# Two-layer trunk: mLSTM/retention hybrid, SSD mixer, two squared-ReLU MLPs, RMS norms

A Trainium2 kernel in Tile, and a series of changes to it. Each change is traced through the code, then its result is given.

The residual `h`, eight chunks of 128 tokens, stays in SBUF throughout; before each sublayer `norm_to_u` normalises it, transposes it on TensorE and stores it as an F32R high part `uh` and low part `ul`. Weights arrive by DMA on the sync queue into `raw` tiles, are split into high and low F32R tiles by ScalarE and VectorE, and are multiplied as three products accumulated in one PSUM bank. `hybrid` walks four head pairs in the order 2, 3, 0, 1, `ssd` walks eight groups with a convolution and a chunked state recurrence, and `mlp` walks sixteen blocks of 256 hidden units. PSUM is divided into four `mm` and four `sc` slots, and SBUF pools reuse slots by tag, several with one or two slots. Tile orders the engines from the tiles each instruction reads and writes, and a tile waits for a slot of its tag until an earlier holder's readers are done.

## The inputs

The reference program's inputs, by name, type and shape:

~~~text
x: float32 [1, 1024, 1024]
norm_mix_w: float32 [2, 1024]
norm_mlp_w: float32 [2, 1024]
hyb_w_in: float32 [1, 1024, 3080]
mlstm_i_bias: float32 [1, 4]
mlstm_f_bias: float32 [1, 4]
mlstm_norm_w: float32 [1, 512]
ret_norm_w: float32 [1, 512]
hyb_w_out: float32 [1, 1024, 1024]
ssd_w_in: float32 [1, 1024, 6176]
ssd_conv_w: float32 [1, 4, 4096]
ssd_conv_b: float32 [1, 4096]
ssd_dt_bias: float32 [1, 32]
ssd_a_log: float32 [1, 32]
ssd_d: float32 [1, 32]
ssd_norm_w: float32 [1, 2048]
ssd_w_out: float32 [1, 2048, 1024]
mlp_w1: float32 [2, 1024, 4096]
mlp_w2: float32 [2, 4096, 1024]
final_norm_w: float32 [1024]
~~~

## The kernel

This version passes the check below.

~~~python
import math
from contextlib import ExitStack
import concourse.bass as bass
import concourse.tile as tile
from concourse import mybir
from concourse.masks import make_identity
F32 = mybir.dt.float32
F32R = mybir.dt.float32r
AF = mybir.ActivationFunctionType
ALU = mybir.AluOpType
P = 128
T = 1024
D = 1024
FF = 4096
NCH = T // P
HALF = 512
CPH = HALF // P
NEG = -1.0e30
class Trunk:
    def __init__(self, ctx, tc):
        self.tc = tc
        self.nc = tc.nc
        def pool(name, bufs, **kw):
            return ctx.enter_context(tc.tile_pool(name=name, bufs=bufs, **kw))
        self.per = pool("per", 1)
        self.wsp = pool("wsp", 1)
        self.sm = pool("sm", 4)
        self.mm = pool("mm", 4, space=bass.MemoryType.PSUM)
        self.sc = pool("sc", 4, space=bass.MemoryType.PSUM)
        nc = self.nc
        self.h = self.per.tile([P, NCH, D], F32, name="h")
        self.uh = self.per.tile([P, 8, T], F32R, name="uh")
        self.ul = self.per.tile([P, 8, T], F32R, name="ul")
        self.ident = self.per.tile([P, P], F32, name="ident")
        make_identity(nc, self.ident)
        self.mhalf = self.per.tile([P, 16], F32, name="mhalf")
        nc.vector.memset(self.mhalf, -0.5)
    def load(self, src):
        raw = self.wsp.tile([P] + list(src.shape[1:]), F32, name="raw", tag="raw", bufs=3)
        self.nc.sync.dma_start(raw, src)
        return raw
    def load_in(self, w, c0):
        return self.load(w[:, c0 : c0 + P].rearrange("(k p) m -> p k m", p=P))
    def load_out(self, w, r0):
        return [self.load(w[r0 + kk * P : r0 + (kk + 1) * P, :]) for kk in range(2)]
    def split(self, raw, hi, lo):
        self.nc.scalar.copy(hi, raw)
        self.nc.vector.tensor_sub(lo, raw, hi.bitcast(F32))
        return hi, lo
    def in_tiles(self):
        return [self.wsp.tile([P, 8, P], F32R, name=n, tag=n, bufs=2) for n in ("inhi", "inlo")]
    def split_in(self, raw):
        return self.split(raw, *self.in_tiles())
    def split_out(self, raws, pool=None):
        pool = pool or self.wsp
        return [
            self.split(
                raw,
                *(pool.tile([P, D], F32R, name=f"{n}{kk}", tag=f"{n}{kk}", bufs=1) for n in ("outhi", "outlo")),
            )
            for kk, raw in enumerate(raws)
        ]
    def split_few(self, cols):
        hi, lo = self.in_tiles()
        self.nc.vector.memset(hi.bitcast(F32), 0.0)
        self.nc.vector.memset(lo.bitcast(F32), 0.0)
        for src, c in cols:
            self.split(src, *(t[:, :, c : c + src.shape[2]] for t in (hi, lo)))
        return hi, lo
    def proj_in(self, w, half):
        hi, lo = w
        ps = self.mm.tile([P, HALF], F32, name="mmps", tag="mm")
        s = slice(half * HALF, (half + 1) * HALF)
        for k in range(8):
            for i, (a, u) in enumerate(((hi, self.uh), (hi, self.ul), (lo, self.uh))):
                self.nc.tensor.matmul(
                    ps, a[:, k], u[:, k, s], start=(k == 0 and i == 0), stop=(k == 7 and i == 2)
                )
        return ps
    def hid_tiles(self, pool):
        return [
            [
                pool.tile([P, HALF], F32R, name=f"hid{x}{kk}", tag=f"hid{x}{kk}")
                for kk in range(2)
            ]
            for x in range(2)
        ]
    def proj_out(self, hid, ws, c, evac):
        hh, hl = hid
        s = slice((c % CPH) * P, (c % CPH + 1) * P)
        for hf in range(2):
            n = slice(hf * HALF, (hf + 1) * HALF)
            ps = self.mm.tile([P, HALF], F32, name="mmps", tag="mm")
            for kk in range(2):
                hi, lo = ws[kk]
                for i, (a, w) in enumerate(((hh[kk], hi), (hh[kk], lo), (hl[kk], hi))):
                    self.nc.tensor.matmul(
                        ps, a[:, s], w[:, n], start=(kk == 0 and i == 0), stop=(kk == 1 and i == 2)
                    )
            evac(ps, c, n)
    def add_to_h(self, ps, c, n):
        self.nc.vector.tensor_add(self.h[:, c, n], self.h[:, c, n], ps)
    def rsqrt(self, x, n, scale, eps, tag):
        nc = self.nc
        v = self.sm.tile([P, n], F32, name="v" + tag, tag="v" + tag)
        nc.vector.tensor_scalar(v, x, scale, eps, op0=ALU.mult, op1=ALU.add)
        r = self.sm.tile([P, n], F32, name="r" + tag, tag="r" + tag)
        nc.gpsimd.tensor_tensor(r, v, self.mhalf[:, :n], op=ALU.pow)
        return r
    def load_norm_w(self, pool, w):
        wb = pool.tile([P, D], F32, name="wb", tag="wb", bufs=1)
        self.nc.sync.dma_start(wb, w.partition_broadcast(P))
        return wb
    def norm_chunk(self, pool, c, wb):
        nc = self.nc
        un = pool.tile([P, D], F32, name="un", tag="un")
        ss = self.sm.tile([P, 1], F32, name="ss", tag="ss")
        nc.scalar.activation(un, self.h[:, c], AF.Square, accum_out=ss)
        r = self.rsqrt(ss, 1, 1.0 / D, 1e-6, "n")
        nc.vector.scalar_tensor_tensor(un, self.h[:, c], r, wb, op0=ALU.mult, op1=ALU.mult)
        return un
    def norm_to_u(self, w):
        nc = self.nc
        with self.tc.tile_pool(name="norm", bufs=3) as pool:
            wb = self.load_norm_w(pool, w)
            for c in range(NCH):
                un = self.norm_chunk(pool, c, wb)
                for q in range(2):
                    pt = self.sc.tile([P, 4, P], F32, name="scps", tag="sc")
                    for j in range(4):
                        k = q * 4 + j
                        nc.tensor.transpose(pt[:, j], un[:, k * P : (k + 1) * P], self.ident)
                    s = (slice(None), slice(q * 4, q * 4 + 4), slice(c * P, (c + 1) * P))
                    nc.scalar.copy(self.uh[s], pt)
                    nc.vector.tensor_sub(self.ul[s], pt, self.uh[s].bitcast(F32))
    def mlp(self, w1, w2):
        nc = self.nc
        nb = FF // 256
        with ExitStack() as ctx:
            tmp = ctx.enter_context(self.tc.tile_pool(name="mlp", bufs=2))
            hp = [ctx.enter_context(self.tc.tile_pool(name=f"mlph{j}", bufs=2)) for j in range(2)]
            wp = [self.wsp, ctx.enter_context(self.tc.tile_pool(name="mlpw", bufs=1))]
            def hidden(b):
                raw1 = [self.load_in(w1, b * 256 + m * P) for m in range(2)]
                raw2 = self.load_out(w2, b * 256)
                hid = [self.hid_tiles(hp[b % 2]) for half in range(2)]
                for m in range(2):
                    w = self.split_in(raw1[m])
                    for half in range(2):
                        ps = self.proj_in(w, half)
                        r = tmp.tile([P, HALF], F32, name="relu", tag="relu")
                        nc.scalar.activation(r, ps, AF.Relu)
                        q = tmp.tile([P, HALF], F32, name="sq", tag="sq")
                        nc.vector.tensor_mul(q, r, r)
                        hi, lo = hid[half][0][m], hid[half][1][m]
                        nc.scalar.activation(hi, r, AF.Square)
                        nc.vector.tensor_sub(lo, q, hi.bitcast(F32))
                return hid, self.split_out(raw2, wp[b % 2])
            def output(blocks, half):
                for c in range(half * CPH, (half + 1) * CPH):
                    for hid, ws in blocks:
                        self.proj_out(hid[half], ws, c, self.add_to_h)
            for b in range(nb - 2):
                blk = hidden(b)
                for half in range(2):
                    output([blk], half)
            blocks = [hidden(b) for b in (nb - 2, nb - 1)]
            for half in range(2):
                output(blocks, half)
    def half_softplus_neg_abs(self, t, x):
        nc = self.nc
        e, d, s, s2, p = t(), t(), t(), t(), t()
        nc.vector.scalar_tensor_tensor(d, x, -1.0, x, op0=ALU.mult, op1=ALU.max)
        nc.scalar.activation(e, d, AF.Exp, scale=-1.0)
        nc.vector.tensor_scalar_add(d, e, 2.0)
        nc.vector.reciprocal(d, d)
        nc.vector.tensor_mul(s, e, d)
        nc.vector.tensor_mul(s2, s, s)
        nc.vector.tensor_scalar_mul(p, s2, 1.0 / 15.0)
        for i in (13, 11, 9, 7, 5, 3):
            nc.vector.scalar_tensor_tensor(p, p, 1.0 / i, s2, op0=ALU.add, op1=ALU.mult)
        nc.vector.scalar_tensor_tensor(p, p, 1.0, s, op0=ALU.add, op1=ALU.mult)
        return p, [e, d, s, s2]
    def hybrid(self, w_in, i_bias, f_bias, m_norm_w, r_norm_w, w_out, consts, rope):
        nc, tc = self.nc, self.tc
        with ExitStack() as ctx:
            one = ctx.enter_context(tc.tile_pool(name="hy1", bufs=1))
            two = ctx.enter_context(tc.tile_pool(name="hy2", bufs=2))
            act = ctx.enter_context(tc.tile_pool(name="hyact", bufs=8))
            C = one.tile([P, consts.shape[1]], F32, name="hyc")
            nc.sync.dma_start(C, consts)
            mneg = C[:, 0:128]
            perm = C[:, 128:256]
            decay = C[:, 256:768].rearrange("p (h t) -> p h t", h=4)
            wq = C[:, 768:1024].rearrange("p (x t) -> p x t", x=2)
            wk_ret = C[:, 1024:1028]
            cdec = C[:, 1028:1030]
            nwr = one.tile([8, P], F32, name="hnwr")
            nc.sync.dma_start(nwr[0:4], m_norm_w.rearrange("(h p) -> h p", p=P))
            nc.sync.dma_start(nwr[4:8], r_norm_w.rearrange("(h p) -> h p", p=P))
            tp = self.sc.tile([P, HALF], F32, name="scps", tag="sc")
            nc.tensor.transpose(tp[:, 0:8], nwr, self.ident[0:8, 0:8])
            nw = one.tile([P, 8], F32, name="hnw")
            nc.vector.tensor_scalar_mul(nw, tp[:, 0:8], 0.5)
            rp = two.tile([P, 2, T], F32, name="rope", tag="wide", bufs=1)
            nc.sync.dma_start(rp, rope)
            nat = None
            for pair in (2, 3, 0, 1):
                ml = pair < 2
                p2 = pair % 2
                if pair == 3:
                    nat, sc_d, nmu_d = self.gates(one, two, act, w_in, i_bias, f_bias)
                base = (0, 256, 512, 1032) if ml else (1544, 1800, 2056, 2568)
                cols = (
                    [base[x] + p2 * P for x in (0, 1)]
                    + [base[2] + p2 * 256 + x * P for x in (0, 1)]
                    + [base[3] + p2 * 256 + x * P for x in (0, 1)]
                )
                tiles = []
                for j in range(4):
                    w = self.split_in(self.load_in(w_in, cols[j]))
                    t2 = []
                    for half in range(2):
                        ps = self.proj_in(w, half)
                        t = act.tile([P, HALF], F32, name=f"hact{half}", tag=f"hact{half}")
                        s = slice(half * HALF, (half + 1) * HALF)
                        if j < 2 and not ml:
                            raw_t = two.tile([P, HALF], F32, name="rraw", tag="hrow")
                            nc.scalar.copy(raw_t, ps)
                            pp = self.sc.tile([P, HALF], F32, name="scps", tag="sc")
                            nc.tensor.matmul(pp, perm, raw_t, start=True, stop=True)
                            nc.vector.tensor_mul(t, pp, rp[:, 1, s])
                            nc.vector.tensor_mul(raw_t, raw_t, rp[:, 0, s])
                            nc.vector.tensor_add(t, t, raw_t)
                        elif j == 0:
                            nc.scalar.mul(t, ps, 0.125)
                        else:
                            nc.scalar.copy(t, ps)
                        t2.append(t)
                    tiles.append(t2)
                qT, kT, v0, v1 = tiles
                if ml:
                    nm = two.tile([P, 2, T], F32, name="nm", tag="wide", bufs=1)
                    for j in range(2):
                        nc.sync.dma_start(
                            nm[:, j], nmu_d[pair * 2 + j].partition_broadcast(P)
                        )
                    for j in range(2):
                        x = nm[:, j].rearrange("p (c t) -> p c t", t=P)
                        nc.vector.tensor_add(
                            x, x, mneg.unsqueeze(1).broadcast_to([P, NCH, P])
                        )
                W = P + 1 if ml else P
                state = None
                nums = []
                for half in range(2):
                    num = two.tile([P, CPH, 2, P + 1], F32, name="num", tag="num")
                    nums.append(num)
                    if ml:
                        scb = two.tile([P, HALF], F32, name="scb", tag="hrow")
                        for j in range(2):
                            nc.sync.dma_start(
                                scb[j * 64 : (j + 1) * 64],
                                sc_d[pair * 2 + j, half * HALF : (half + 1) * HALF].partition_broadcast(64),
                            )
                    for cc in range(CPH):
                        c = half * CPH + cc
                        s = slice(cc * P, (cc + 1) * P)
                        tr = self.sc.tile([P, 4, P], F32, name="scps", tag="sc")
                        for j, src in enumerate((kT, v0, v1)):
                            nc.tensor.transpose(tr[:, j], src[half][:, s], self.ident)
                        va = two.tile([P, 2, P + 1], F32, name="va", tag="va")
                        nc.scalar.copy(va[:, :, 0:P], tr[:, 1:3])
                        if ml:
                            nc.gpsimd.memset(va[:, :, P : P + 1], 1.0)
                        kw = two.tile([P, 2, 64], F32, name="kw", tag="kw")
                        if ml:
                            wkc = nat[:, 1, pair * 2 : pair * 2 + 2, c : c + 1]
                        else:
                            wkc = wk_ret[:, p2 * 2 : p2 * 2 + 2].unsqueeze(2)
                        nc.vector.tensor_mul(
                            kw,
                            tr[:, 0].rearrange("p (h d) -> p h d", h=2),
                            wkc.broadcast_to([P, 2, 64]),
                        )
                        bank = [
                            self.sc.tile([P, HALF], F32, name="scps", tag="sc") for _ in range(2)
                        ]
                        for j in range(2):
                            r = slice(j * 64, (j + 1) * 64)
                            nc.tensor.matmul(
                                bank[j][:, 0:P], kT[half][r, s], qT[half][r, s], start=True, stop=True
                            )
                        pt = two.tile([P, 2, P], F32, name="pt", tag="pt")
                        for j in range(2):
                            if ml:
                                hd = pair * 2 + j
                                nc.scalar.activation(
                                    pt[:, j],
                                    nm[:, j, c * P : (c + 1) * P],
                                    AF.Exp,
                                    bias=nat[:, 0, hd, c : c + 1],
                                )
                                nc.vector.tensor_mul(pt[:, j], pt[:, j], bank[j][:, 0:P])
                            else:
                                nc.vector.tensor_mul(
                                    pt[:, j], decay[:, p2 * 2 + j], bank[j][:, 0:P]
                                )
                        if c > 0:
                            qs = two.tile([P, P], F32, name="qs", tag="qs")
                            nc.vector.tensor_mul(
                                qs,
                                qT[half][:, s],
                                scb[:, s] if ml else wq[:, p2],
                            )
                        for j in range(2):
                            r = slice(j * 64, (j + 1) * 64)
                            av = bank[j][:, P : P + W]
                            nc.tensor.matmul(
                                av, pt[:, j], va[:, j, 0:W], start=True, stop=(c == 0)
                            )
                            if c > 0:
                                nc.tensor.matmul(
                                    av, qs[r], state[r, 0:W], start=False, stop=True
                                )
                            nc.scalar.copy(num[:, cc, j, 0:W], av)
                        if c < NCH - 1:
                            dc = self.sc.tile([P, HALF], F32, name="scps", tag="sc")
                            for j in range(2):
                                r = slice(j * 64, (j + 1) * 64)
                                nc.tensor.matmul(
                                    dc[r, 0:W], kw[:, j], va[:, j, 0:W], start=True, stop=True
                                )
                            new = two.tile([P, P + 1], F32, name="state", tag="state")
                            if c == 0:
                                nc.vector.tensor_copy(new[:, 0:W], dc[:, 0:W])
                            else:
                                nc.vector.scalar_tensor_tensor(
                                    new[:, 0:W],
                                    state[:, 0:W],
                                    scb[:, cc * P + P - 1 : cc * P + P] if ml else cdec[:, p2 : p2 + 1],
                                    dc[:, 0:W],
                                    op0=ALU.mult,
                                    op1=ALU.add,
                                )
                            state = new
                    self.headnorm(two, num, nat, pair, half, ml)
                gs = []
                for j in range(2):
                    w = self.split_in(self.load_in(w_in, cols[4 + j]))
                    t2 = []
                    for half in range(2):
                        ps = self.proj_in(w, half)
                        t = act.tile([P, HALF], F32, name="hgate", tag="hgate", bufs=4)
                        nc.scalar.activation(t, ps, AF.Tanh, scale=0.5)
                        if ml:
                            hd = pair * 2 + j
                            nc.vector.tensor_scalar(
                                t, t, 1.0, nw[:, hd : hd + 1], op0=ALU.add, op1=ALU.mult
                            )
                        else:
                            nc.vector.scalar_tensor_tensor(t, t, 1.0, ps, op0=ALU.add, op1=ALU.mult)
                        t2.append(t)
                    gs.append(t2)
                ws = self.split_out(self.load_out(w_out, pair * 256))
                for half in range(2):
                    num = nums[half]
                    hid = self.hid_tiles(one)
                    for j in range(2):
                        ht = self.sc.tile([P, HALF], F32, name="scps", tag="sc")
                        for cc in range(CPH):
                            nc.tensor.transpose(
                                ht[:, cc * P : (cc + 1) * P], num[:, cc, j, 0:P], self.ident
                            )
                        gt = gs[j][half]
                        hd = 4 + p2 * 2 + j
                        if ml:
                            nc.vector.tensor_mul(gt, gt, ht)
                        else:
                            nc.vector.scalar_tensor_tensor(
                                gt, gt, nw[:, hd : hd + 1], ht, op0=ALU.mult, op1=ALU.mult
                            )
                        nc.scalar.copy(hid[0][j], gt)
                        nc.vector.tensor_sub(hid[1][j], gt, hid[0][j].bitcast(F32))
                    for cc in range(CPH):
                        self.proj_out(hid, ws, half * CPH + cc, self.add_to_h)
    def gates(self, one, two, act, w_in, i_bias, f_bias):
        nc, tc = self.nc, self.tc
        raw = one.tile([P, 8, 8], F32, name="graw")
        nc.sync.dma_start(raw, w_in[:, 1024:1032].rearrange("(k p) m -> p k m", p=P))
        w = self.split_few([(raw[:, :, 0:4], 0), (raw[:, :, 4:8], 32)])
        bias = one.tile([64, 1], F32, name="gbias")
        nc.sync.dma_start(bias[0:4], i_bias.unsqueeze(1))
        nc.sync.dma_start(bias[32:36], f_bias.unsqueeze(1))
        free = []
        def t():
            if not free:
                pack = two.tile([P, CPH, 2, P + 1], F32, name="num", tag="num")
                free.extend(pack[0:32, j // 2, j % 2, 0:P] for j in range(8))
            return free.pop(0)
        ig, fg = t(), t()
        for half in range(2):
            ps = self.proj_in(w, half)
            rows = act.tile([P, HALF], F32, name="hgate", tag="hgate", bufs=4)
            for x, dst in ((0, ig), (32, fg)):
                nc.scalar.activation(
                    rows[x : x + 4], ps[x : x + 4], AF.Identity, bias=bias[x : x + 4]
                )
                for h in range(4):
                    o = h * 8 + half * 4
                    nc.sync.dma_start(
                        dst[o : o + 4], rows[x + h : x + h + 1].rearrange("o (c t) -> o c t", t=P)
                    )
        p, spare = self.half_softplus_neg_abs(t, fg)
        free.extend(spare)
        b, e, mx, mu, ones = t(), t(), t(), t(), t()
        nc.vector.memset(ones, 1.0)
        nc.vector.tensor_scalar_min(fg, fg, 0.0)
        nc.vector.scalar_tensor_tensor(fg, p, -2.0, fg, op0=ALU.mult, op1=ALU.add)
        nc.vector.tensor_tensor_scan(b, ones, fg, 0.0, op0=ALU.mult, op1=ALU.add)
        nc.vector.tensor_sub(e, ig, b)
        nc.vector.tensor_tensor_scan(mx, e, e, -3.0e38, op0=ALU.max, op1=ALU.max)
        last = one.tile([32, 2], F32, name="glast")
        nc.vector.tensor_copy(last[:, 0:1], b[:, P - 1 : P])
        nc.vector.tensor_copy(last[:, 1:2], mx[:, P - 1 : P])
        lastr = one.tile([4, 8, 2], F32, name="glastr")
        for h in range(4):
            nc.sync.dma_start(lastr[h : h + 1], last[h * 8 : (h + 1) * 8])
        mrow = one.tile([4, 9], F32, name="gmrow")
        nc.vector.memset(mrow[:, 0:1], 0.0)
        nc.vector.tensor_tensor_scan(
            mrow[:, 1:9], lastr[:, :, 1], lastr[:, :, 0], 0.0, op0=ALU.max, op1=ALU.add
        )
        mprev = one.tile([32, 1], F32, name="gmprev")
        for h in range(4):
            nc.sync.dma_start(mprev[h * 8 : (h + 1) * 8], mrow[h : h + 1, 0:8])
        nc.vector.tensor_scalar(mu, mx, mprev, None, op0=ALU.max)
        nmu, scl, wk, en = t(), t(), t(), t()
        nc.vector.tensor_scalar_mul(nmu, mu, -1.0)
        nc.scalar.activation(scl, nmu, AF.Exp, bias=mprev)
        nc.scalar.activation(wk, e, AF.Exp, bias=nmu[:, P - 1 : P])
        nc.vector.tensor_add(b, b, mu)
        nc.scalar.activation(en, b, AF.Exp, scale=-1.0)
        nmu_d = tc.dram_tile([4, T], F32, name="nmu_d")
        sc_d = tc.dram_tile([4, T], F32, name="sc_d")
        for dst, src in ((nmu_d, nmu), (sc_d, scl)):
            nc.sync.dma_start(dst.rearrange("h (c t) -> (h c) t", t=P), src)
        nat = one.tile([P, 3, 4, NCH], F32, name="gnat")
        tp = self.sc.tile([P, 3, 32], F32, name="scps", tag="sc", padded_shape=[P, 16, 32])
        for j, src in enumerate((e, wk, en)):
            nc.tensor.transpose(tp[:, j], src, self.ident[0:32, 0:32])
        nc.vector.tensor_copy(nat.rearrange("p j h c -> p j (h c)"), tp)
        return nat, sc_d, nmu_d
    def headnorm(self, pool, num, nat, pair, half, ml):
        nc = self.nc
        st = pool.tile([P, CPH, 2, 6], F32, name="bst", tag="bst")
        mv = pool.tile([P, CPH, 2, 2], F32, name="bmv", tag="bmv")
        for cc in range(CPH):
            for j in range(2):
                nc.vector.bn_stats(st[:, cc, j], num[:, cc, j, 0:P])
                nc.vector.bn_aggr(mv[:, cc, j], st[:, cc, j])
        sc = pool.tile([P, CPH, 2], F32, name="hsc", tag="hsc")
        pw = self.mhalf[:, 0:8].rearrange("p (c h) -> p c h", c=CPH)
        if ml:
            r = pool.tile([P, CPH, 2], F32, name="hr", tag="hr")
            en = nat[:, 2, pair * 2 : pair * 2 + 2, half * CPH : (half + 1) * CPH]
            nc.vector.scalar_tensor_tensor(
                r, num[:, :, :, P], -1.0, en.rearrange("p h c -> p c h"), op0=ALU.mult, op1=ALU.max
            )
            nc.vector.tensor_max(r, r, num[:, :, :, P])
            nc.vector.reciprocal(r, r)
            nc.vector.tensor_mul(sc, r, r)
            nc.vector.tensor_mul(sc, sc, mv[:, :, :, 1])
            nc.vector.tensor_scalar_add(sc, sc, 1e-5)
            nc.gpsimd.tensor_tensor(sc, sc, pw, op=ALU.pow)
            nc.vector.tensor_mul(sc, sc, r)
        else:
            nc.vector.tensor_scalar_add(sc, mv[:, :, :, 1], 1e-5)
            nc.gpsimd.tensor_tensor(sc, sc, pw, op=ALU.pow)
        for cc in range(CPH):
            for j in range(2):
                nc.vector.tensor_scalar(
                    num[:, cc, j, 0:P],
                    num[:, cc, j, 0:P],
                    mv[:, cc, j, 0:1],
                    sc[:, cc, j : j + 1],
                    op0=ALU.subtract,
                    op1=ALU.mult,
                )
    def ssd(self, w_in, conv_w, conv_b, dt_bias, a_log, d_skip, norm_w, w_out, mask):
        nc, tc = self.nc, self.tc
        with ExitStack() as ctx:
            one = ctx.enter_context(tc.tile_pool(name="ss1", bufs=1))
            two = ctx.enter_context(tc.tile_pool(name="ss2", bufs=2))
            act = ctx.enter_context(tc.tile_pool(name="ssact", bufs=8))
            mneg = one.tile([P, P], F32, name="mneg")
            nc.sync.dma_start(mneg, mask)
            ones = one.tile([P, 1], F32, name="ones1")
            nc.vector.memset(ones, 1.0)
            cw = one.tile([P, 5, 32], F32, name="cw")
            taps = act.tile([P, HALF], F32, name="sz", tag="sz", bufs=4)
            nc.sync.dma_start(taps[:, 0:P], conv_w.rearrange("k (j p) -> (k j) p", p=P))
            nc.sync.dma_start(taps[0:32, P : 2 * P], conv_b.rearrange("(j p) -> j p", p=P))
            nc.sync.dma_start(taps[0:16, 2 * P : 3 * P], norm_w.rearrange("(j p) -> j p", p=P))
            nc.sync.dma_start(taps[:, 3 * P : 3 * P + 32], d_skip.partition_broadcast(P))
            tp = self.sc.tile([P, HALF], F32, name="scps", tag="sc")
            nc.tensor.transpose(tp[:, 0:P], taps[:, 0:P], self.ident)
            nc.tensor.transpose(tp[:, P : P + 32], taps[0:32, P : 2 * P], self.ident[0:32, 0:32])
            nc.tensor.transpose(
                tp[:, P + 32 : P + 48], taps[0:16, 2 * P : 3 * P], self.ident[0:16, 0:16]
            )
            nc.vector.tensor_scalar_mul(cw.rearrange("p k j -> p (k j)"), tp[:, 0 : P + 32], 0.5)
            nw = one.tile([P, 16], F32, name="snw")
            nc.vector.tensor_copy(nw, tp[:, P + 32 : P + 48])
            dsk = one.tile([P, 16], F32, name="dsk")
            for j in range(2):
                r = slice(j * 64, (j + 1) * 64)
                nc.vector.tensor_copy(
                    dsk[r], taps[r, 3 * P : 3 * P + 32].rearrange("p (t j) -> p t j", j=2)[:, :, j]
                )
            nat, cs_d, ecs_d, dec = self.ssd_dt(one, act, w_in, dt_bias, a_log)
            for g in range(8):
                conv = []
                for j in range(4):
                    jt = (g * 2, g * 2 + 1, 16 + g, 24 + g)[j]
                    w = self.split_in(self.load_in(w_in, 2048 + jt * P))
                    outs = []
                    prev = None
                    for half in range(2):
                        ps = self.proj_in(w, half)
                        t = act.tile([P, HALF], F32, name=f"sact{half}", tag=f"sact{half}")
                        xr = two.tile([P, HALF + 3], F32, name="xr", tag="xr", bufs=3)
                        if half == 0:
                            nc.gpsimd.memset(xr[:, 0:3], 0.0)
                        else:
                            nc.gpsimd.tensor_copy(xr[:, 0:3], prev[:, HALF : HALF + 3])
                        nc.scalar.copy(xr[:, 3 : 3 + HALF], ps)
                        nc.scalar.activation(
                            t, ps, AF.Identity, scale=cw[:, 3, jt : jt + 1], bias=cw[:, 4, jt : jt + 1]
                        )
                        for k in range(3):
                            nc.vector.scalar_tensor_tensor(
                                t, xr[:, k : k + HALF], cw[:, k, jt : jt + 1], t, op0=ALU.mult, op1=ALU.add
                            )
                        th = two.tile([P, HALF], F32, name="th", tag="th", bufs=1)
                        nc.scalar.activation(th, t, AF.Tanh)
                        nc.vector.scalar_tensor_tensor(t, th, 1.0, t, op0=ALU.add, op1=ALU.mult)
                        outs.append(t)
                        prev = xr
                    conv.append(outs)
                x0, x1, bT, cT = conv
                hs = slice(g * 4, g * 4 + 4)
                state = None
                for half in range(2):
                    o = half * HALF
                    eh = two.tile([P, 2, HALF], F32, name="eh", tag="eh", bufs=1)
                    for tl in range(2):
                        for j in range(2):
                            nc.sync.dma_start(
                                eh[j * 64 : (j + 1) * 64, tl],
                                ecs_d[g * 4 + tl * 2 + j, o : o + HALF].partition_broadcast(64),
                            )
                    cbp = self.sc.tile([P, CPH, P], F32, name="scps", tag="sc")
                    for cc in range(CPH):
                        s = slice(cc * P, (cc + 1) * P)
                        nc.tensor.matmul(
                            cbp[:, cc], bT[half][:, s], cT[half][:, s], start=True, stop=True
                        )
                    cb = two.tile([P, CPH, P], F32, name="cb", tag="cb", bufs=1)
                    nc.scalar.copy(cb, cbp)
                    y = (x0[half], x1[half])
                    for cc in range(CPH):
                        c = half * CPH + cc
                        s = slice(cc * P, (cc + 1) * P)
                        par, q = c % 2, c // 2
                        cb4 = two.tile([P, 4, P], F32, name="cb4", tag="cb4", bufs=3)
                        nc.sync.dma_start(
                            cb4, cs_d[hs, c * P : (c + 1) * P].partition_broadcast(P)
                        )
                        nc.gpsimd.tensor_add(cb4, cb4, mneg.unsqueeze(1).broadcast_to([P, 4, P]))
                        for h in range(4):
                            nc.scalar.activation(
                                cb4[:, h], cb4[:, h], AF.Exp, bias=nat[:, 2, par, g * 4 + h, q : q + 1]
                            )
                        nc.vector.tensor_mul(
                            cb4, cb4, cb[:, cc].unsqueeze(1).broadcast_to([P, 4, P])
                        )
                        tr = self.sc.tile([P, 4, P], F32, name="scps", tag="sc")
                        for j, src in enumerate((x0, x1, bT)):
                            nc.tensor.transpose(tr[:, j], src[half][:, s], self.ident)
                        xn = tr[:, 0:2].rearrange("p a (h d) -> p (a h) d", h=2)
                        xd = two.tile([P, 4, 64], F32, name="xd", tag="xd")
                        nc.vector.tensor_mul(
                            xd, xn, nat[:, 0, par, hs, q : q + 1].broadcast_to([P, 4, 64])
                        )
                        yp = self.sc.tile([P, 4, P], F32, name="scps", tag="sc")
                        for h in range(4):
                            r = slice((h % 2) * 64, (h % 2) * 64 + 64)
                            nc.tensor.matmul(
                                yp[r, h // 2], xd[:, h], cb4[:, h], start=True, stop=True
                            )
                        if c > 0:
                            for tl in range(2):
                                nc.tensor.matmul(
                                    yp[:, 2 + tl],
                                    state[:, tl * P : (tl + 1) * P],
                                    cT[half][:, s],
                                    start=True,
                                    stop=True,
                                )
                        if c < NCH - 1:
                            xw = two.tile([P, 4, 64], F32, name="xw", tag="xw")
                            nc.vector.tensor_mul(
                                xw, xn, nat[:, 1, par, hs, q : q + 1].broadcast_to([P, 4, 64])
                            )
                            bn = two.tile([P, P], F32, name="bn", tag="bn")
                            nc.scalar.copy(bn, tr[:, 2])
                            ds_ = self.sc.tile([P, HALF], F32, name="scps", tag="sc")
                            nc.tensor.matmul(
                                ds_[:, 0:256], bn, xw.rearrange("p h d -> p (h d)"), start=True, stop=True
                            )
                            new = two.tile([P, 256], F32, name="sst", tag="sst")
                            if c == 0:
                                nc.scalar.copy(new, ds_[:, 0:256])
                            else:
                                nc.gpsimd.tensor_mul(
                                    new.rearrange("p (h d) -> p h d", h=4),
                                    state.rearrange("p (h d) -> p h d", h=4),
                                    dec[:, hs, c : c + 1].broadcast_to([P, 4, 64]),
                                )
                                nc.vector.tensor_add(new, new, ds_[:, 0:256])
                        if c > 0:
                            nc.vector.tensor_mul(eh[:, :, s], eh[:, :, s], yp[:, 2:4])
                        for tl in range(2):
                            nc.vector.scalar_tensor_tensor(
                                y[tl][:, s],
                                y[tl][:, s],
                                dsk[:, g * 2 + tl : g * 2 + tl + 1],
                                yp[:, tl],
                                op0=ALU.mult,
                                op1=ALU.add,
                            )
                            if c > 0:
                                nc.vector.tensor_add(y[tl][:, s], y[tl][:, s], eh[:, tl, s])
                        if c < NCH - 1:
                            state = new
                zs = []
                for j in range(2):
                    w = self.split_in(self.load_in(w_in, g * 256 + j * P))
                    outs = []
                    for half in range(2):
                        ps = self.proj_in(w, half)
                        t = act.tile([P, HALF], F32, name="sz", tag="sz", bufs=4)
                        nc.scalar.activation(t, ps, AF.Tanh, scale=0.5)
                        nc.vector.scalar_tensor_tensor(t, t, 1.0, ps, op0=ALU.add, op1=ALU.mult)
                        outs.append(t)
                    zs.append(outs)
                ws = self.split_out(self.load_out(w_out, g * 256))
                for half in range(2):
                    hid = self.hid_tiles(one)
                    y = (x0[half], x1[half])
                    for j in range(2):
                        zt = zs[j][half]
                        nc.vector.tensor_mul(zt, zt, y[j])
                        nc.scalar.activation(y[j], zt, AF.Square)
                        w1 = nw[:, g * 2 + j : g * 2 + j + 1]
                        nc.scalar.mul(hid[0][j], zt, w1)
                        nc.vector.scalar_tensor_tensor(
                            hid[1][j], zt, w1, hid[0][j].bitcast(F32), op0=ALU.mult, op1=ALU.subtract
                        )
                    nc.gpsimd.tensor_add(y[0], y[0], y[1])
                    sp = self.sc.tile([P, HALF], F32, name="scps", tag="sc")
                    for cc in range(CPH):
                        nc.tensor.matmul(
                            sp[:, cc : cc + 1], y[0][:, cc * P : (cc + 1) * P], ones, start=True, stop=True
                        )
                    r = self.rsqrt(sp[:, 0:CPH], CPH, 1.0 / 256.0, 4e-5, "y")
                    def evac(ps, c, n, r=r):
                        nc.vector.scalar_tensor_tensor(
                            self.h[:, c, n],
                            ps,
                            r[:, c % CPH : c % CPH + 1],
                            self.h[:, c, n],
                            op0=ALU.mult,
                            op1=ALU.add,
                        )
                    for cc in range(CPH):
                        self.proj_out(hid, ws, half * CPH + cc, evac)
    def ssd_dt(self, one, act, w_in, dt_bias, a_log):
        nc, tc = self.nc, self.tc
        free, packs = [], []
        def t():
            if not free:
                tag = f"sact{len(packs) % 2}"
                pack = act.tile([P, HALF], F32, name=tag, tag=tag)
                packs.append(pack)
                free.extend(pack[:, j * 256 : (j + 1) * 256] for j in range(2))
            return free.pop(0)
        raw = t().rearrange("p (k m) -> p k m", k=8)
        nc.sync.dma_start(raw, w_in[:, 6144:6176].rearrange("(k p) m -> p k m", p=P))
        w = self.split_few([(raw, 0)])
        bias = one.tile([32, 1], F32, name="dbias")
        nc.sync.dma_start(bias, dt_bias.unsqueeze(1))
        d0 = tc.dram_tile([32, T], F32, name="dt_d")
        for half in range(2):
            ps = self.proj_in(w, half)
            rows = act.tile([P, HALF], F32, name="sz", tag="sz", bufs=4)
            nc.scalar.activation(rows[0:32], ps[0:32], AF.Identity, bias=bias)
            nc.sync.dma_start(d0[:, half * HALF : (half + 1) * HALF], rows[0:32])
        x = t()
        nc.sync.dma_start(x, d0.rearrange("h (q t) -> (h q) t", q=4))
        a = one.tile([P, 1], F32, name="da")
        al = one.tile([32, 5], F32, name="dal")
        nc.sync.dma_start(al[:, 4:5], a_log.unsqueeze(1))
        nc.vector.tensor_copy(al[:, 0:4], al[:, 4:5].broadcast_to([32, 4]))
        ad = tc.dram_tile([32, 4], F32, name="a_d")
        nc.sync.dma_start(ad, al[:, 0:4])
        nc.sync.dma_start(a, ad.rearrange("h (q o) -> (h q) o", o=1))
        nc.scalar.activation(a, a, AF.Exp)
        p, spare = self.half_softplus_neg_abs(t, x)
        free.extend(spare)
        dt, cs, te, ecs, one_t, ncs = t(), t(), t(), t(), t(), t()
        nc.vector.memset(one_t, 1.0)
        nc.vector.tensor_scalar_max(x, x, 0.0)
        nc.vector.scalar_tensor_tensor(dt, p, 2.0, x, op0=ALU.mult, op1=ALU.add)
        nc.vector.tensor_scalar(x, dt, a, -1.0, op0=ALU.mult, op1=ALU.mult)
        for j in range(2):
            s = slice(j * P, (j + 1) * P)
            nc.vector.tensor_tensor_scan(cs[:, s], one_t[:, s], x[:, s], 0.0, op0=ALU.mult, op1=ALU.add)
            nc.scalar.activation(
                te[:, s], cs[:, s], AF.Exp, scale=-1.0, bias=cs[:, (j + 1) * P - 1 : (j + 1) * P]
            )
        nc.vector.tensor_mul(te, te, dt)
        nc.scalar.activation(ecs, cs, AF.Exp)
        nc.vector.tensor_scalar_mul(ncs, cs, -1.0)
        cs_d = tc.dram_tile([32, T], F32, name="cs_d")
        ecs_d = tc.dram_tile([32, T], F32, name="ecs_d")
        for dst, src in ((cs_d, cs), (ecs_d, ecs)):
            nc.sync.dma_start(dst.rearrange("h (q t) -> (h q) t", q=4), src)
        dec = one.tile([P, 32, NCH], F32, name="dec")
        dl = one.tile([P, 2], F32, name="dlast")
        nc.vector.tensor_copy(dl, ecs.rearrange("p (j t) -> p j t", j=2)[:, :, P - 1])
        dec_d = tc.dram_tile([32, NCH], F32, name="dec_d")
        nc.sync.dma_start(dec_d.rearrange("h (q j) -> (h q) j", q=4), dl)
        nc.sync.dma_start(dec, dec_d.partition_broadcast(P))
        nat = one.tile([P, 3, 2, 32, 4], F32, name="dnat")
        for j, src in enumerate((dt, te, ncs)):
            tp = self.sc.tile([P, 4, P], F32, name="scps", tag="sc")
            for par in range(2):
                nc.tensor.transpose(tp[:, par], src[:, par * P : (par + 1) * P], self.ident)
            nc.vector.tensor_copy(nat[:, j].rearrange("p a h q -> p a (h q)"), tp[:, 0:2])
        return nat, cs_d, ecs_d, dec
def trunk(ctx, tc, a, out, upto=99):
    k = Trunk(ctx, tc)
    nc = k.nc
    for c in range(NCH):
        nc.sync.dma_start(k.h[:, c], a["x"][0, c * P : (c + 1) * P, :])
    k.norm_to_u(a["norm_mix_w"][0])
    k.hybrid(
        a["hyb_w_in"][0], a["mlstm_i_bias"][0], a["mlstm_f_bias"][0], a["mlstm_norm_w"][0],
        a["ret_norm_w"][0], a["hyb_w_out"][0], a["hyb_consts"], a["rope"],
    )
    if upto > 1:
        k.norm_to_u(a["norm_mlp_w"][0])
        k.mlp(a["mlp_w1"][0], a["mlp_w2"][0])
    if upto > 2:
        k.norm_to_u(a["norm_mix_w"][1])
        k.ssd(
            a["ssd_w_in"][0], a["ssd_conv_w"][0], a["ssd_conv_b"][0], a["ssd_dt_bias"][0],
            a["ssd_a_log"][0], a["ssd_d"][0], a["ssd_norm_w"][0], a["ssd_w_out"][0], a["mask"],
        )
    if upto > 3:
        k.norm_to_u(a["norm_mlp_w"][1])
        k.mlp(a["mlp_w1"][1], a["mlp_w2"][1])
    if upto > 4:
        fin = ctx.enter_context(tc.tile_pool(name="fin", bufs=3))
        wb = k.load_norm_w(fin, a["final_norm_w"])
    for c in range(NCH):
        y = k.norm_chunk(fin, c, wb) if upto > 4 else k.h[:, c]
        nc.sync.dma_start(out[0, c * P : (c + 1) * P, :], y)
def shape_constants():
    import numpy as np
    f = np.float32
    idx = np.arange(P, dtype=f)
    keep = idx[:, None] <= idx[None, :]
    mneg = np.where(keep, f(0), f(NEG)).astype(f)
    perm = np.zeros((P, P), f)
    for m in range(P):
        if m % 64 < 32:
            perm[m + 32, m] = -1.0
        else:
            perm[m - 32, m] = 1.0
    lg = np.log(f(1.0) - f(2.0) ** (f(-5.0) - np.arange(4, dtype=f))).astype(f)
    rel = np.maximum(idx[None, :] - idx[:, None], f(0))
    decay = np.where(keep[:, None, :], np.exp(rel[:, None, :] * lg[None, :, None]), f(0)) * f(0.125)
    wq = np.exp((idx + f(1))[None, :] * lg[:, None]) * f(0.125)
    wq = np.stack([np.repeat(wq[2 * x : 2 * x + 2], 64, axis=0) for x in range(2)], axis=1)
    wk = np.exp((f(P) - f(1) - idx)[:, None] * lg[None, :])
    cd = np.exp(f(P) * lg)
    cd = np.stack([np.repeat(cd[2 * x : 2 * x + 2], 64) for x in range(2)], axis=1)
    consts = np.concatenate(
        [mneg, perm, decay.reshape(P, 512), wq.reshape(P, 256), wk, cd], axis=1
    ).astype(f)
    inv = (f(10000.0) ** (-np.arange(0, 64, 2, dtype=f) / f(64))).astype(f)
    ang = (np.arange(T, dtype=f)[None, :] * inv[:, None]).astype(f)
    rope = np.stack([np.tile(np.cos(ang), (4, 1)), np.tile(np.sin(ang), (4, 1))], axis=1)
    return {"hyb_consts": consts, "rope": np.ascontiguousarray(rope.astype(f)), "mask": mneg}
_INS = [
    "x", "norm_mix_w", "norm_mlp_w", "hyb_w_in", "mlstm_i_bias", "mlstm_f_bias", "mlstm_norm_w",
    "ret_norm_w", "hyb_w_out", "ssd_w_in", "ssd_conv_w", "ssd_conv_b", "ssd_dt_bias", "ssd_a_log",
    "ssd_d", "ssd_norm_w", "ssd_w_out", "mlp_w1", "mlp_w2", "final_norm_w",
]
def kernel(**inputs):
    import numpy as _np
    import concourse.bacc as _bacc
    from concourse.bass_utils import run_bass_kernel_spmd as _run
    nc = _bacc.Bacc("TRN2", target_bir_lowering=False, num_devices=1, dynamic_dma_scratch_size=1024)
    arrays, aps = {}, {}
    given = {name: inputs[name] for name in _INS}
    given.update(shape_constants())
    for name, v in given.items():
        v = _np.ascontiguousarray(v)
        arrays[f"in_{name}_dram"] = v
        aps[name] = nc.dram_tensor(
            f"in_{name}_dram", v.shape, mybir.dt.from_np(v.dtype), kind="ExternalInput"
        ).ap()
    out = nc.dram_tensor("out_0_dram", (1, T, D), F32, kind="ExternalOutput").ap()
    with tile.TileContext(nc) as tc:
        with ExitStack() as ctx:
            trunk(ctx, tc, aps, out)
    r = _run(nc, [arrays], core_ids=[0])
    return r.results[0]["out_0_dram"]
~~~

## The check

Each version is built for the chip and then run in the instruction-level simulator with its race detector on. The run must end, and the outputs must be finite and agree with the reference within bounds. A version can fail by a data race (a PSUM bank conflict among them), a semaphore race, a deadlock, NaN or inf, wrong values, a read of memory that it has not written, or a refusal by the build. The simulator fills memory that was never written with NaN and refuses most reads of bytes that still belong to an earlier tile. Tile gives a tile its slot at its first write; tiles of one tag take their slots in the order in which the code first writes them, while other ready work may be reordered; a deadlock over slots is found when the kernel is built.

## Change 1, to the kernel above

~~~diff
--- before.py
+++ after.py
@@ -47,21 +47,17 @@
         self.nc.scalar.copy(hi, raw)
         self.nc.vector.tensor_sub(lo, raw, hi.bitcast(F32))
         return hi, lo
-    def in_tiles(self):
-        return [self.wsp.tile([P, 8, P], F32R, name=n, tag=n, bufs=2) for n in ("inhi", "inlo")]
+    def split_tiles(self, shape, pool=None):
+        return [
+            (pool or self.wsp).tile([P] + shape, F32R, name=n, tag=n, bufs=2 if pool else 4)
+            for n in ("whi", "wlo")
+        ]
     def split_in(self, raw):
-        return self.split(raw, *self.in_tiles())
+        return self.split(raw, *self.split_tiles([8, P]))
     def split_out(self, raws, pool=None):
-        pool = pool or self.wsp
-        return [
-            self.split(
-                raw,
-                *(pool.tile([P, D], F32R, name=f"{n}{kk}", tag=f"{n}{kk}", bufs=1) for n in ("outhi", "outlo")),
-            )
-            for kk, raw in enumerate(raws)
-        ]
+        return [self.split(raw, *self.split_tiles([D], pool)) for raw in raws]
     def split_few(self, cols):
-        hi, lo = self.in_tiles()
+        hi, lo = self.split_tiles([8, P])
         self.nc.vector.memset(hi.bitcast(F32), 0.0)
         self.nc.vector.memset(lo.bitcast(F32), 0.0)
         for src, c in cols:
@@ -69,7 +65,7 @@
         return hi, lo
     def proj_in(self, w, half):
         hi, lo = w
-        ps = self.mm.tile([P, HALF], F32, name="mmps", tag="mm")
+        ps = self.mm.tile([P, HALF], F32, name="mmin", tag="mm")
         s = slice(half * HALF, (half + 1) * HALF)
         for k in range(8):
             for i, (a, u) in enumerate(((hi, self.uh), (hi, self.ul), (lo, self.uh))):
~~~

The change merges the split-weight tags into `whi` and `wlo`, made by `split_tiles` with a `bufs` chosen from `pool`, and renames one PSUM tile. Two things are to be checked: whether every request for `whi` and `wlo` in `self.wsp` asks for the same `bufs`, and whether block `nb - 2` can hold its output weights while `hidden(nb - 1)` splits its input weights.

`split_tiles` asks for `bufs=2 if pool else 4`. `split_in` and `split_few` call it without a pool, and `hybrid` calls `self.split_out(self.load_out(w_out, pair * 256))` without one too, so every `whi` request in `self.wsp` through `hybrid` carries 4. In `mlp`, `wp = [self.wsp, ...]` hands the pool itself to `split_out` for even `b`. In `hidden(0)` two `split_in` calls ask `self.wsp` for `whi` with 4, and then `self.split_out(raw2, wp[b % 2])` asks the same pool for `whi` with 2. One tag owns one set of `bufs` slots, so the two counts contradict each other at that call.

`nb` is 16, so block 14 uses `wp[0]`. Under a count of four, its two `whi` and two `wlo` output tiles leave two slots of each, which the two `split_in` calls of `hidden(15)` fill; block 15's output weights go to `mlpw`. That place would hold, but the build stops already in `hidden(0)` of the first `mlp`, at the second count for `whi`.

Verdict: the build refuses it.

Result: the version was refused by the build.

~~~text
AssertionError: In a pool, same tags must have the same bufs, align_bytes and offset, but bufs 2 != 4 or align_bytes 32 != 32 or offset None != None for whi
  line 160, in mlp: blk = hidden(b)
  line 154, in hidden: return hid, self.split_out(raw2, wp[b % 2])
  line 58, in split_out: return [self.split(raw, *self.split_tiles([D], pool)) for raw in raws]
  line 52, in split_tiles: (pool or self.wsp).tile([P] + shape, F32R, name=n, tag=n, bufs=2 if pool else 4)
~~~

## Change 2, to the kernel above

~~~diff
--- before.py
+++ after.py
@@ -35,37 +35,41 @@
         make_identity(nc, self.ident)
         self.mhalf = self.per.tile([P, 16], F32, name="mhalf")
         nc.vector.memset(self.mhalf, -0.5)
-    def load(self, src):
-        raw = self.wsp.tile([P] + list(src.shape[1:]), F32, name="raw", tag="raw", bufs=3)
-        self.nc.sync.dma_start(raw, src)
-        return raw
     def load_in(self, w, c0):
-        return self.load(w[:, c0 : c0 + P].rearrange("(k p) m -> p k m", p=P))
-    def load_out(self, w, r0):
-        return [self.load(w[r0 + kk * P : r0 + (kk + 1) * P, :]) for kk in range(2)]
-    def split(self, raw, hi, lo):
-        self.nc.scalar.copy(hi, raw)
-        self.nc.vector.tensor_sub(lo, raw, hi.bitcast(F32))
-        return hi, lo
-    def in_tiles(self):
-        return [self.wsp.tile([P, 8, P], F32R, name=n, tag=n, bufs=2) for n in ("inhi", "inlo")]
-    def split_in(self, raw):
-        return self.split(raw, *self.in_tiles())
-    def split_out(self, raws, pool=None):
-        pool = pool or self.wsp
+        lo = self.wsp.tile([P, 8, P], F32R, name="inlo", tag="inlo", bufs=3)
+        src = w[:, c0 : c0 + P].rearrange("(k p) m -> p k m", p=P)
+        self.nc.sync.dma_start(lo, src.bitcast(F32R))
+        return lo
+    def split_in(self, lo):
+        hi = self.wsp.tile([P, 8, P], F32R, name="inhi", tag="inhi", bufs=2)
+        return self.split(hi, lo)
+    def load_out(self, w, r0, pool=None):
+        ws = []
+        for kk in range(2):
+            lo = (pool or self.wsp).tile([P, D], F32R, name=f"outlo{kk}", tag=f"outlo{kk}", bufs=1)
+            self.nc.sync.dma_start(lo, w[r0 + kk * P : r0 + (kk + 1) * P, :].bitcast(F32R))
+            ws.append(lo)
+        return ws
+    def split_out(self, ws, pool=None):
         return [
             self.split(
-                raw,
-                *(pool.tile([P, D], F32R, name=f"{n}{kk}", tag=f"{n}{kk}", bufs=1) for n in ("outhi", "outlo")),
+                (pool or self.wsp).tile([P, D], F32R, name=f"outhi{kk}", tag=f"outhi{kk}", bufs=1), lo
             )
-            for kk, raw in enumerate(raws)
+            for kk, lo in enumerate(ws)
         ]
+    def split(self, hi, lo):
+        self.nc.scalar.copy(hi, lo.bitcast(F32))
+        self.nc.vector.tensor_sub(lo, lo.bitcast(F32), hi.bitcast(F32))
+        return hi, lo
     def split_few(self, cols):
-        hi, lo = self.in_tiles()
+        hi = self.wsp.tile([P, 8, P], F32R, name="inhi", tag="inhi", bufs=2)
+        lo = self.wsp.tile([P, 8, P], F32R, name="inlo", tag="inlo", bufs=3)
         self.nc.vector.memset(hi.bitcast(F32), 0.0)
         self.nc.vector.memset(lo.bitcast(F32), 0.0)
         for src, c in cols:
-            self.split(src, *(t[:, :, c : c + src.shape[2]] for t in (hi, lo)))
+            a, b = (t[:, :, c : c + src.shape[2]] for t in (hi, lo))
+            self.nc.scalar.copy(a, src)
+            self.nc.vector.tensor_sub(b, src, a.bitcast(F32))
         return hi, lo
     def proj_in(self, w, half):
         hi, lo = w
@@ -107,8 +111,8 @@
         r = self.sm.tile([P, n], F32, name="r" + tag, tag="r" + tag)
         nc.gpsimd.tensor_tensor(r, v, self.mhalf[:, :n], op=ALU.pow)
         return r
-    def load_norm_w(self, pool, w):
-        wb = pool.tile([P, D], F32, name="wb", tag="wb", bufs=1)
+    def load_norm_w(self, w):
+        wb = self.per.tile([P, D], F32, name="wb", tag="wb")
         self.nc.sync.dma_start(wb, w.partition_broadcast(P))
         return wb
     def norm_chunk(self, pool, c, wb):
@@ -121,8 +125,8 @@
         return un
     def norm_to_u(self, w):
         nc = self.nc
+        wb = self.load_norm_w(w)
         with self.tc.tile_pool(name="norm", bufs=3) as pool:
-            wb = self.load_norm_w(pool, w)
             for c in range(NCH):
                 un = self.norm_chunk(pool, c, wb)
                 for q in range(2):
@@ -208,8 +212,6 @@
             for pair in (2, 3, 0, 1):
                 ml = pair < 2
                 p2 = pair % 2
-                if pair == 3:
-                    nat, sc_d, nmu_d = self.gates(one, two, act, w_in, i_bias, f_bias)
                 base = (0, 256, 512, 1032) if ml else (1544, 1800, 2056, 2568)
                 cols = (
                     [base[x] + p2 * P for x in (0, 1)]
@@ -345,6 +347,8 @@
                                 )
                             state = new
                     self.headnorm(two, num, nat, pair, half, ml)
+                if pair == 2:
+                    nat, sc_d, nmu_d = self.gates(one, two, act, w_in, i_bias, f_bias)
                 gs = []
                 for j in range(2):
                     w = self.split_in(self.load_in(w_in, cols[4 + j]))
@@ -773,8 +777,8 @@
         k.norm_to_u(a["norm_mlp_w"][1])
         k.mlp(a["mlp_w1"][1], a["mlp_w2"][1])
     if upto > 4:
-        fin = ctx.enter_context(tc.tile_pool(name="fin", bufs=3))
-        wb = k.load_norm_w(fin, a["final_norm_w"])
+        wb = k.load_norm_w(a["final_norm_w"])
+    fin = ctx.enter_context(tc.tile_pool(name="fin", bufs=3))
     for c in range(NCH):
         y = k.norm_chunk(fin, c, wb) if upto > 4 else k.h[:, c]
         nc.sync.dma_start(out[0, c * P : (c + 1) * P, :], y)
~~~

The change loads weights straight into F32R `lo` tiles, splits them in place, moves `wb` into `self.per`, and calls `gates` after pair 2's `headnorm`. Two things are to be checked: whether `nc.sync.dma_start` may write an F32R tile from a source bitcast to F32R, and whether `gates` can get its `num` slots while pair 2's `nums` still have later readers.

`load_in` makes `lo` an F32R tile and issues `self.nc.sync.dma_start(lo, src.bitcast(F32R))`, a DMA on the sync engine's hardware path. The Trainium skill's page "DMA: Bandwidth & Descriptors" says that a float32r source is read as float32, so a float32r destination always casts, and that only GpSimd's DMAs may cast, a rule enforced at build time. Equal dtypes on both sides therefore do not make this a plain copy. The first such transfer is traced in `hybrid` at pair 2, `j` = 0, column 1544, and it is refused there.

The call to `gates` is a second fault. Pair 2's `nums` hold both `num` slots until the transposes into `ht`, which now follow `gates`. The first pack of `gates` needs a `num` slot; its `tp` is first written from `e` in that pack; and the `ht` tiles come after `tp` in tag `sc`, which closes a circle. Slots are assigned only on leaving the `TileContext`, while the DMA line is met as `hybrid` is being traced, so the cast stops the build first.

Verdict: the build refuses it.

Result: the version was refused by the build.

~~~text
ValueError: only gpsimd can initiate dmas that cast (dtypes that differ, or float32r to float32r), but attempted to cast in_=AP(tensor=DRamTensorHandle(name='in_hyb_w_in_dram', shape=VecI64([1, 1024, 3080]), dtype=dt.float32r, base_partition=0, manual_sbuf_range=None, manual_base_name=None, donated_from=None), offset=1544, ap=[[3080, 128], [394240, 8], [1, 128]], const_val=None, runtime_checks=(), dep_tracking_offset=None) to out=AP(tensor=Tile(name='inlo_290', shape=VecI64([128, 8, 128]), dtype=dt.float32r, base_partition=0, manual_sbuf_range=None, manual_base_name=None, donated_from=None), offset=0, ap=[[1024, 128], [128, 8], [1, 128]], const_val=None, runtime_checks=(), dep_tracking_offset=None)
  line 834, in kernel: trunk(ctx, tc, aps, out)
  line 763, in trunk: k.hybrid(
[cut]
~~~

## Change 3, to the kernel above

~~~diff
--- before.py
+++ after.py
@@ -35,37 +35,42 @@
         make_identity(nc, self.ident)
         self.mhalf = self.per.tile([P, 16], F32, name="mhalf")
         nc.vector.memset(self.mhalf, -0.5)
-    def load(self, src):
-        raw = self.wsp.tile([P] + list(src.shape[1:]), F32, name="raw", tag="raw", bufs=3)
-        self.nc.sync.dma_start(raw, src)
-        return raw
     def load_in(self, w, c0):
-        return self.load(w[:, c0 : c0 + P].rearrange("(k p) m -> p k m", p=P))
-    def load_out(self, w, r0):
-        return [self.load(w[r0 + kk * P : r0 + (kk + 1) * P, :]) for kk in range(2)]
-    def split(self, raw, hi, lo):
-        self.nc.scalar.copy(hi, raw)
-        self.nc.vector.tensor_sub(lo, raw, hi.bitcast(F32))
-        return hi, lo
-    def in_tiles(self):
-        return [self.wsp.tile([P, 8, P], F32R, name=n, tag=n, bufs=2) for n in ("inhi", "inlo")]
-    def split_in(self, raw):
-        return self.split(raw, *self.in_tiles())
-    def split_out(self, raws, pool=None):
-        pool = pool or self.wsp
+        lo = self.wsp.tile([P, 8, P], F32, name="inlo", tag="inlo", bufs=3)
+        src = w[:, c0 : c0 + P].rearrange("(k p) m -> p k m", p=P)
+        self.nc.sync.dma_start(lo, src)
+        return lo
+    def split_in(self, lo):
+        hi = self.wsp.tile([P, 8, P], F32R, name="inhi", tag="inhi", bufs=2)
+        return self.split(hi, lo)
+    def load_out(self, w, r0, pool=None):
+        ws = []
+        for kk in range(2):
+            lo = (pool or self.wsp).tile([P, D], F32, name=f"outlo{kk}", tag=f"outlo{kk}", bufs=1)
+            self.nc.sync.dma_start(lo, w[r0 + kk * P : r0 + (kk + 1) * P, :])
+            ws.append(lo)
+        return ws
+    def split_out(self, ws, pool=None):
         return [
             self.split(
-                raw,
-                *(pool.tile([P, D], F32R, name=f"{n}{kk}", tag=f"{n}{kk}", bufs=1) for n in ("outhi", "outlo")),
+                (pool or self.wsp).tile([P, D], F32R, name=f"outhi{kk}", tag=f"outhi{kk}", bufs=1), lo
             )
-            for kk, raw in enumerate(raws)
+            for kk, lo in enumerate(ws)
         ]
+    def split(self, hi, lo):
+        self.nc.scalar.copy(hi, lo)
+        self.nc.vector.tensor_sub(lo.bitcast(F32R), lo, hi.bitcast(F32))
+        return hi, lo.bitcast(F32R)
     def split_few(self, cols):
-        hi, lo = self.in_tiles()
+        hi = self.wsp.tile([P, 8, P], F32R, name="inhi", tag="inhi", bufs=2)
+        lo = self.wsp.tile([P, 8, P], F32, name="inlo", tag="inlo", bufs=3)
         self.nc.vector.memset(hi.bitcast(F32), 0.0)
-        self.nc.vector.memset(lo.bitcast(F32), 0.0)
+        self.nc.vector.memset(lo, 0.0)
+        lo = lo.bitcast(F32R)
         for src, c in cols:
-            self.split(src, *(t[:, :, c : c + src.shape[2]] for t in (hi, lo)))
+            a, b = (t[:, :, c : c + src.shape[2]] for t in (hi, lo))
+            self.nc.scalar.copy(a, src)
+            self.nc.vector.tensor_sub(b, src, a.bitcast(F32))
         return hi, lo
     def proj_in(self, w, half):
         hi, lo = w
@@ -107,8 +112,8 @@
         r = self.sm.tile([P, n], F32, name="r" + tag, tag="r" + tag)
         nc.gpsimd.tensor_tensor(r, v, self.mhalf[:, :n], op=ALU.pow)
         return r
-    def load_norm_w(self, pool, w):
-        wb = pool.tile([P, D], F32, name="wb", tag="wb", bufs=1)
+    def load_norm_w(self, w):
+        wb = self.per.tile([P, D], F32, name="wb", tag="wb")
         self.nc.sync.dma_start(wb, w.partition_broadcast(P))
         return wb
     def norm_chunk(self, pool, c, wb):
@@ -121,8 +126,8 @@
         return un
     def norm_to_u(self, w):
         nc = self.nc
+        wb = self.load_norm_w(w)
         with self.tc.tile_pool(name="norm", bufs=3) as pool:
-            wb = self.load_norm_w(pool, w)
             for c in range(NCH):
                 un = self.norm_chunk(pool, c, wb)
                 for q in range(2):
@@ -142,7 +147,7 @@
             wp = [self.wsp, ctx.enter_context(self.tc.tile_pool(name="mlpw", bufs=1))]
             def hidden(b):
                 raw1 = [self.load_in(w1, b * 256 + m * P) for m in range(2)]
-                raw2 = self.load_out(w2, b * 256)
+                raw2 = self.load_out(w2, b * 256, wp[b % 2])
                 hid = [self.hid_tiles(hp[b % 2]) for half in range(2)]
                 for m in range(2):
                     w = self.split_in(raw1[m])
@@ -208,8 +213,6 @@
             for pair in (2, 3, 0, 1):
                 ml = pair < 2
                 p2 = pair % 2
-                if pair == 3:
-                    nat, sc_d, nmu_d = self.gates(one, two, act, w_in, i_bias, f_bias)
                 base = (0, 256, 512, 1032) if ml else (1544, 1800, 2056, 2568)
                 cols = (
                     [base[x] + p2 * P for x in (0, 1)]
@@ -345,6 +348,8 @@
                                 )
                             state = new
                     self.headnorm(two, num, nat, pair, half, ml)
+                if pair == 2:
+                    nat, sc_d, nmu_d = self.gates(one, two, act, w_in, i_bias, f_bias)
                 gs = []
                 for j in range(2):
                     w = self.split_in(self.load_in(w_in, cols[4 + j]))
@@ -773,8 +778,8 @@
         k.norm_to_u(a["norm_mlp_w"][1])
         k.mlp(a["mlp_w1"][1], a["mlp_w2"][1])
     if upto > 4:
-        fin = ctx.enter_context(tc.tile_pool(name="fin", bufs=3))
-        wb = k.load_norm_w(fin, a["final_norm_w"])
+        wb = k.load_norm_w(a["final_norm_w"])
+    fin = ctx.enter_context(tc.tile_pool(name="fin", bufs=3))
     for c in range(NCH):
         y = k.norm_chunk(fin, c, wb) if upto > 4 else k.h[:, c]
         nc.sync.dma_start(out[0, c * P : (c + 1) * P, :], y)
~~~

The change loads weights into F32 `lo` tiles, splits them in place through F32R views, moves `wb` into `self.per`, and calls `gates` after pair 2's `headnorm`. Two things are to be checked: whether each `lo` is read by `scalar.copy` before `tensor_sub` overwrites it as F32R, and whether `gates` can get its `num` slots while pair 2's `nums` still have later readers.

In `split`, `self.nc.scalar.copy(hi, lo)` reads `lo` and writes `hi`. The `tensor_sub` into `lo.bitcast(F32R)` reads that `hi`, so Tile makes it wait for the copy, and it replaces each element of `lo` by its own remainder. The DMA fills an F32 tile from an F32 source. So `lo` is read before it is overwritten.

Tag `num` of pool `two` has two slots, and pair 2's `nums` take both. Their last readers are the transposes into `ht`, which now follow `gates` in the code. Inside `gates`, `ig` and `fg` lie in a third `num` tile, first written by the DMAs into `dst`, and it waits for a slot. `e` is computed in that tile, and `tp`, tag `sc`, is first written by the transpose of `e`. The `ht` tiles carry `sc` too and come after `tp`, so they cannot be written before it. The pack waits for `nums`, `nums` for `ht`, `ht` for `tp`, and `tp` for the pack. Two `rows` and the two tiles of `gs[0]` meanwhile fill all four `hgate` slots. No `num` slot is ever released.

Verdict: it deadlocks.

Result: the version deadlocked.

~~~text
DeadlockException: Deadlock detected!
Tile outlo0_1923 (needed by I-1924, InstDMACopy from kernel.py::50) is waiting for a slot of tag 'outlo0' (without tag= or offset=, a tile's tag is its name) of pool 'wsp' (bufs=1); all of that tag's slots are held by outlo0_1088.
Tile outlo1_1925 (needed by I-1926, InstDMACopy from kernel.py::50) is waiting for a slot of tag 'outlo1' (without tag= or offset=, a tile's tag is its name) of pool 'wsp' (bufs=1); all of that tag's slots are held by outlo1_1090.
Tile wb_8502 (needed by I-8503, InstDMACopy from kernel.py::117) is waiting for a slot of tag 'wb' (without tag= or offset=, a tile's tag is its name) of pool 'per' (bufs=1); all of that tag's slots are held by wb_3824.
[cut]
~~~
